# A change to a kernel

A Trainium2 kernel in raw Bass. Each change is traced through the code before it is run; then its result is given, and at the end why.

## The inputs

From the reference program:

~~~python
D_MODEL = 2048
BATCH = 1
SEQ = 512
DEPTH = 1
DEC_BATCH = 8
DEC_SEQ = 1
PAST_LEN = 2048
PAGE_SIZE = 128
HEAD_DIM = 128
N_HEADS = D_MODEL // HEAD_DIM
N_KV_HEADS = 4
KV_GROUP = N_HEADS // N_KV_HEADS
ATT_WIDTH = N_HEADS * HEAD_DIM
KV_WIDTH = N_KV_HEADS * HEAD_DIM
IDX_HEADS = 16
IDX_DIM = 128
IDX_SCALE = (IDX_HEADS * IDX_DIM) ** -0.5
TOPK_MAX = 256
Q_BLOCK = 128
POOL_WINDOWS = (2, 4, 8, 16)
POOL_GROUPS = 4
POOL_WIDTH = D_MODEL // 2
POOL_GROUP_DIM = POOL_WIDTH // POOL_GROUPS
POOL_STATE = max(POOL_WINDOWS) - 1
ROPE_THETA = 10000.0
EPS = 1e-6
IN_SIZES = (ATT_WIDTH, KV_WIDTH, KV_WIDTH, IDX_HEADS * IDX_DIM, IDX_DIM, IDX_HEADS,
            ATT_WIDTH, POOL_WIDTH, POOL_WIDTH, D_MODEL, D_MODEL)
IN_WIDTH = sum(IN_SIZES)
kernel_name = 'dsa_pool_gated_hybrid_step'
_drawn_inputs = setup_inputs
def setup_inputs(seed: int = 0) -> dict:
    key = jax.random.key(seed)
    ks = jax.random.split(key, 20)
    f = jnp.float32
    n_pages = PAST_LEN // PAGE_SIZE
    n_used = DEC_BATCH * n_pages
    n_pool = n_used + max(n_used // 4, 1)
    def nrm(k, shape, s):
        return jax.random.normal(k, shape, f) * s
    page_table = jax.random.permutation(ks[8], n_pool)[:n_used].reshape(DEC_BATCH, n_pages).astype(jnp.int32)
    return {
        'x_prompt': nrm(ks[0], (BATCH, SEQ, D_MODEL), 1.0),
        'x_sample': nrm(ks[1], (DEC_BATCH, DEC_SEQ, D_MODEL), 1.0),
        'c_prompt': nrm(ks[2], (BATCH, D_MODEL), 1.0),
        'c_sample': nrm(ks[3], (DEC_BATCH, D_MODEL), 1.0),
        'cache_k': nrm(ks[4], (DEPTH, n_pool, PAGE_SIZE, N_KV_HEADS, HEAD_DIM), 1.0),
        'cache_v': nrm(ks[5], (DEPTH, n_pool, PAGE_SIZE, N_KV_HEADS, HEAD_DIM), 1.0),
        'cache_kidx': nrm(ks[6], (DEPTH, n_pool, PAGE_SIZE, IDX_DIM), 1.0),
        'state_pool': nrm(ks[7], (DEPTH, DEC_BATCH, POOL_STATE, POOL_WIDTH), 1.0),
        'page_table': page_table,
        'g_norm': 1.0 + nrm(ks[9], (DEPTH, D_MODEL), 0.01),
        'w_ada': nrm(ks[10], (DEPTH, D_MODEL, 3 * D_MODEL), 0.5 * D_MODEL ** -0.5),
        'b_ada': nrm(ks[11], (DEPTH, 3 * D_MODEL), 0.01),
        'w_in': nrm(ks[12], (DEPTH, D_MODEL, IN_WIDTH), D_MODEL ** -0.5),
        'w_pool': nrm(ks[13], (DEPTH, POOL_GROUPS, POOL_GROUP_DIM, POOL_GROUP_DIM), POOL_GROUP_DIM ** -0.5),
        's_pool': 1.0 + nrm(ks[14], (DEPTH, POOL_WIDTH), 0.1),
        'w_a_proj': nrm(ks[15], (DEPTH, ATT_WIDTH, D_MODEL), ATT_WIDTH ** -0.5),
        'w_b_proj': nrm(ks[16], (DEPTH, POOL_WIDTH, D_MODEL), POOL_WIDTH ** -0.5),
        'w_out': nrm(ks[17], (DEPTH, D_MODEL, D_MODEL), D_MODEL ** -0.5),
        'g_final': 1.0 + nrm(ks[18], (D_MODEL,), 0.01),
    }
def setup_inputs(seed=0):
    import zlib
    import numpy as np
    out = dict(_drawn_inputs(seed))
    spreads = {}
    factors = {'g_norm': 5.916, 'b_ada': 4.969, 'g_final': 5.658}
    for name, (base, spread) in spreads.items():
        noise = np.random.default_rng([zlib.crc32(name.encode()), seed]).standard_normal(out[name].shape)
        drawn = base * np.exp(spread * noise) if base else spread * noise
        out[name] = __import__('jax').numpy.asarray(drawn.astype(out[name].dtype))
    for name, factor in factors.items():
        out[name] = (out[name] * factor).astype(out[name].dtype)
    return out
~~~

## The kernel

This version passes the check below. Parts that the changes do not touch are left out, as marked.

~~~python
from contextlib import ExitStack
import numpy as np
import concourse.bass as bass
import concourse.mybir as mybir
F32 = mybir.dt.float32
F32R = mybir.dt.float32r
BF16 = mybir.dt.bfloat16
U32 = mybir.dt.uint32
I32 = mybir.dt.int32
ALU = mybir.AluOpType
ACT = mybir.ActivationFunctionType
AX = mybir.AxisListType
# ... lines 13 to 16 left out
NB = 8
# ... lines 18 to 21 left out
PAST = 2048
PAGES = PAST // P
# ... lines 24 to 36 left out
ADA_CHUNKS = [4, 0, 5, 1, 6, 2, 7, 3]
# ... lines 38 to 51 left out
class Chain:
# ... lines 53 to 57 left out
    def step(self, ins):
        self.count(ins)
        self.eng.wait_ge(self.sem, self.at + self.k)
    at = 0
    def enter(self, i, first, per):
        self.base += self.k
        self.at = self.base + (i - first) * per
        self.k, self.per = 0, per
# ... lines 66 to 70 left out
def build(nc, t, out):
# ... lines 72 to 96 left out
    scoreS = at("scoreS", A1, [NB, PAST + 8])
# ... lines 98 to 214 left out
    ps = ctx.enter_context(nc.psum_tensor("ps", [P, 4, 512], F32))
# ... lines 216 to 226 left out
    S = sem
# ... lines 228 to 240 left out
    def _(sp):
        def load(q, p, src, first=False):
# ... lines 243 to 351 left out
        for n in range(2, 2 * 8):
# ... lines 353 to 356 left out
            c, part = divmod(n - 4, 3)
            if n >= 4 and part < 2:
                load_gate_unit(4 * c + 2 * part)
                load_gate_unit(4 * c + 2 * part + 1)
            if n >= 7 and part == 0:
# ... lines 362 to 396 left out
    def _(pool):
        def low_part(p, a, b):
            return nc.gpsimd.tensor_tensor(wlo[p][:, a:b], raw[p][:, a:b], whi[p][:, a:b].bitcast(F32), ALU.subtract)
        def lo(q, p, n=2048):
            pool.wait_ge(hi_ready[p], q + p)
            for part in range(3):
                low_part(p, part * n // 4, (part + 1) * n // 4)
# ... lines 404 to 437 left out
        pool.wait_ge(S("si_hr"), 5)
# ... lines 439 to 483 left out
    def _(act):
        def hi(q, p, first=False, n=2048):
# ... lines 486 to 546 left out
        hi(Q_A, 1, first=True)
# ... lines 548 to 555 left out
        def relu_scores(h, first=False):
# ... lines 557 to 566 left out
        relu_scores(0, first=True)
# ... lines 568 to 572 left out
        def chunk_keys(u):
            act.wait_ge(S("si_T"), u + 1)
            if u >= 4:
                act.wait_ge(S("si_qk"), u // 4)
            nc.scalar.copy(kiTc[u % 4][:].rearrange("p (c r) -> p r c", r=4),
                           ps[:, 2, :].rearrange("p (r c) -> p r c", r=4)).then_inc(S("si_ka"), 1)
        def block_relu(n, width=512):
            act.wait_ge(S("si_qk"), 2 * n + 2 if n < 4 else 9)
            if n:
                act.wait_ge(S("si_hr"), n)
# ... lines 583 to 598 left out
        def body_c(h, first=False):
# ... lines 600 to 620 left out
        body_c(0, first=True)
# ... lines 622 to 643 left out
        def merge_b(j, first=False, n=1024):
# ... lines 645 to 650 left out
        merge_b(0, first=True)
# ... lines 652 to 704 left out
        def out_squares(c, first=False, final=False):
# ... lines 706 to 730 left out
        out_squares(0, first=True)
# ... lines 732 to 735 left out
    def _(dve):
        v = nc.vector
        chain = Chain(dve, sem("dve_chain"))
        step = chain.step
# ... lines 740 to 840 left out
                           ident[0:HEADS, 0:HEADS].unsqueeze(1).broadcast_to([HEADS, NB, HEADS])))
        step(v.memset(accS[:, P:1280], 0.0))
        for b in (1, 2, 3):
            last = v.tensor_scalar(accS[:, OFF[b] + b * P:OFF[b] + (b + 1) * P], tri[:], 1e8, None, ALU.mult)
        step(last)
        def add_scores(h, first=False):
            dve.wait_ge(S("idx_relu"), h + 1)
            if not first:
                dve.wait_ge(S("idx_acc"), h)
            for b in (1, 2, 3):
                a = accS[:, OFF[b]:OFF[b] + (b + 1) * P]
                last = v.scalar_tensor_tensor(a, reluP[:, OFF[b]:OFF[b] + (b + 1) * P],
                                              wiq[:, bass.ds((b - 1) * HEADS + h, 1)], a, ALU.mult, ALU.add)
            last.then_inc(S("idx_acc"), 1)
        def index_query(i, p, first=False):
            h = 2 * i + p
            if not first:
                dve.wait_ge(S("idx_mm"), h - 1)
            rope(Q_A + 1 + i, p, N_A + 1 + i, qiT[p][:], S("qi_ready"), h + 1,
                 src=ps[:, 0:2, 0:HALF] if first and not p else None, split=qis[p])
            v.tensor_copy(qiS_rows[:, :, :, bass.ds(h, 1)],
                          qiT[p][:, SEQ:TOK].rearrange("p (r j) -> p r j", j=4).unsqueeze(3))
        dve.wait_ge(unit_done[0], Q_A + 1)
        step(v.tensor_copy(kis[:, 0, :], kiT[:, 0:SEQ]))
        step(v.tensor_tensor(kis[:, 1, :], kiT[:, 0:SEQ], kis[:, 0, :].bitcast(F32), ALU.subtract))
        index_query(0, 0, first=True)
        dve.wait_ge(S("ki_T"), 1)
        v.tensor_copy(wiq, ps[:, 3, 0:48])
        v.tensor_tensor(wiD, ps[:, 3, 48:56], own8, ALU.mult).then_inc(S("wiD_ready"), 1)
        v.tensor_copy(kistok[:], ps[0:NB, 1, 0:P])
        v.tensor_copy(kitok[:].rearrange("p t d -> p (t d)"), ps[:, 0, :]).then_inc(S("ki_tok_ready"), 1)
        dve.wait_ge(S("ki_tok_ready"), 1)
        index_query(0, 1, first=True)
        add_scores(0, first=True)
        with dve.Fori(1, 8) as i:
            chain.enter(i, 1, 4)
            index_query(i, 0)
            add_scores(2 * i - 1)
            index_query(i, 1)
            add_scores(2 * i)
        chain.leave(7)
        rounds = [(b, r) for b in (1, 2, 3) for r in range(TOPK_P // 8)]
        def prompt_round(b):
            a = accS[:, OFF[b]:OFF[b] + (b + 1) * P]
            step(v.max(max8, a))
            step(v.match_replace(a, max8, a, TAKEN))
        def kv_rows(j):
            dve.wait_ge(S("kv_T"), j + 1)
            dst = ktok if j < 4 else vtok
            c = (j % 4) * P
            v.tensor_copy(dst[:, :, c:c + P], ps[:, 0, :].rearrange("p (t d) -> p t d", d=P)
                          ).then_inc(S("kv_evac"), 1)
        def sample_quarter(n):
            dve.wait_ge(S("si_hr"), n + 1)
            v.tensor_copy(scoreS[:, 512 * n:512 * n + 512], ps[0:NB, 1, :]).then_inc(S("si_q"), 1)
        for j in range(8):
            q, p = Q_B + j // 2, j % 2
            if j in (3, 5, 7):
                sample_quarter((j - 3) // 2)
            if j < 4:
                rope(q, p, N_B + j // 2, kT[:, j, :], S("kv_ready"), j + 1)
            else:
                dve.wait_ge(unit_done[p], q + 1)
                dve.wait_ge(S("kv_T"), j - 1)
                v.tensor_copy(vS[:, j - 4, :], acc[p][:, 1, SEQ - HALF:HALF])
                v.tensor_copy(halves(vT[p][:]), accv[p]).then_inc(S("kv_ready"), 1)
            if j == 0:
                add_scores(15)
                dve.wait_ge(S("idx_acc"), 16)
            if j:
                kv_rows(j - 1)
            for b, _ in rounds[max(7 * j - 7, 0):7 * j]:
                prompt_round(b)
        kv_rows(7)
        v.tensor_copy(maskb[:, 0:P], tri[:])
        for b in (1, 2, 3):
            last = v.tensor_scalar(maskb[:, OFF[b]:OFF[b] + (b + 1) * P], accS[:, OFF[b]:OFF[b] + (b + 1) * P],
                                   -2e38, MASKED, ALU.is_gt, ALU.mult)
        step(last)
        sample_quarter(3)
# ... lines 921 to 929 stand in the diff
            v.tensor_tensor(silu_ga[:, h, 0:SEQ], ps[:, 3, :], silu_ga[:, h, 0:SEQ], ALU.mult
                            ).then_inc(S("attn_evac"), 1)
        def pt_copy(hp1):
            dve.wait_ge(S("attn_T"), hp1)
            v.tensor_copy(probT[:, 512:1024], ps[:, 1, :])
            v.tensor_copy(probT[:, 1024:1280], ps[:, 2, 0:256]).then_inc(S("pt_dve"), 1)
        def body_c(h, first=False):
# ... lines 937 to 942 stand in the diff
            step(v.max(max8[0:NB], a))
            if not first:
                pt_copy(h)
            step(v.max_index(idx8[:], max8[0:NB], a))
            chain.count(v.tensor_copy(idxS[:, bass.ds(8 * h, 8)], idx8[:]))
            step(v.match_replace(a, max8[0:NB], a, TAKEN))
            dve.wait_ge(S("ega_ready"), h + 1)
            step(v.tensor_scalar(ebuf[:], ebuf[:], 1.0, None, ALU.add))
            step(v.reciprocal(ebuf[:], ebuf[:]))
            dve.wait_ge(S("attn_qk"), h + 1)
            for b in range(4):
                bank, c = S_AT[b]
                o = ps[:, bank, c:c + (b + 1) * P]
                last = v.tensor_tensor(o, o, maskb[:, OFF[b]:OFF[b] + (b + 1) * P], ALU.add)
            step(last)
            for b in range(4):
                bank, c = S_AT[b]
                last = v.reduce_max(mxq[:, b:b + 1], ps[:, bank, c:c + (b + 1) * P], AX.X)
            step(last)
            v.tensor_scalar(nmq, mxq, -ATT_SCALE, None, ALU.mult).then_inc(S("nm_ready"), 1)
            if first:
                dve.wait_ge(S("out_front"), 6 * 16)
            v.tensor_tensor(halves(silu_ga[:, h, :]), accv[1], halves(ebuf[:]), ALU.mult).then_inc(acc_free[1], 1)
            dve.wait_ge(acc_free[1], N_C + h + 1)
            v.tensor_copy(sgaS[:, h, :], silu_ga[:, h, SEQ:TOK]).then_inc(S("sga_ready"), 1)
            if not first:
                evac(h - 1, h)
            dve.wait_ge(S("exp_done"), h + 1)
            step(v.reciprocal(rq, sumq))
            for b in range(4):
# ... lines 973 to 979 stand in the diff
            chain.enter(h, 1, 10)
            body_c(h)
        chain.leave(HEADS - 1)
        pt_copy(HEADS)
        evac(HEADS - 1, HEADS)
        dve.wait_ge(S("attn_evac"), HEADS)
        dve.wait_ge(S("att_stored"), HEADS * 16)
        v.memset(ub[0][:, 0:16], 0.0)
        v.memset(ub[1][:, 0:16], 0.0).then_inc(S("front_done"), 1)
        dve.wait_ge(S("front_done"), 1)
        for g, w in enumerate(WINDOWS):
            for p in range(2):
                j = 2 * g + p
                dve.wait_ge(unit_done[p], Q_D + 2 * g + 1)
                if j >= 2:
                    dve.wait_ge(S("u_T"), j - 1)
                v.tensor_copy(ub[p][:, 16:16 + HALF], acc[p][:, 0, 0:HALF])
                v.tensor_copy(ub[p][:, 16 + HALF:16 + SEQ], acc[p][:, 1, 0:SEQ - HALF])
                v.tensor_copy(ext[p][:, :, 15:16], acc[p][:, 1, SEQ - HALF:HALF].unsqueeze(2)).then_inc(acc_free[p], 1)
                dve.wait_ge(S("state_T"), j + 1)
                v.tensor_copy(ext[p][:, :, 0:STATE],
                              ps[:, p, 0:NB * STATE].rearrange("p (b s) -> p b s", s=STATE)).then_inc(S("u_ready"), 1)
                dve.wait_ge(S("u_ready"), j + 1)
                src, s = ub[p], 1
                n = 0
                while s < w:
                    step(v.tensor_tensor(win[n % 2][:, 2 * s - 1:], src[:, 2 * s - 1:], src[:, s - 1:16 + SEQ - s],
                                         ALU.add))
                    src, s, n = win[n % 2], 2 * s, n + 1
                if j >= 2:
                    dve.wait_ge(S("mix_mm"), 2 * g)
                r = win[n % 2]
                step(v.tensor_tensor(r[:, 0:16], src[:, 16:32], rcnt[:, 16 * g:16 * g + 16], ALU.mult))
                v.tensor_tensor(pooled[:, p, 0:16], r[:, 0:16], ub[p][:, 16:32], ALU.subtract)
                v.scalar_tensor_tensor(pooled[:, p, 16:SEQ], src[:, 32:16 + SEQ], 1.0 / w, ub[p][:, 32:16 + SEQ],
                                       ALU.mult, ALU.subtract)
                step(v.tensor_reduce(wsum8[:], ext[p][:, :, 16 - w:16], AX.X, ALU.add))
                v.scalar_tensor_tensor(pooled[:, p, SEQ:TOK], wsum8[:], 1.0 / w, ext[p][:, :, 15], ALU.mult,
                                       ALU.subtract).then_inc(S("pooled_ready"), 1)
                if j >= 2 and p == 0:
                    dve.wait_ge(S("out_pool"), 16 * (2 * g + 1))
                dve.wait_ge(S("u_T"), j + 1)
                v.tensor_copy(pstage[:, p * P:(p + 1) * P], ps[0:STATE, p, 128:256])
                v.tensor_copy(sstage[:, p * P:(p + 1) * P], ps[0:NB, p, 256:384]).then_inc(S("u_tok_ready"), 1)
            for p in range(2):
                j = 2 * g + p
                dve.wait_ge(S("egb_ready"), j + 1)
                step(v.tensor_scalar(e_back[:], e_back[:], 1.0, None, ALU.add))
                step(v.reciprocal(e_back[:], e_back[:]))
                if j:
                    dve.wait_ge(S("pool_hi_ready"), j)
                v.tensor_tensor(halves(e_back[:]), accv[p], halves(e_back[:]), ALU.mult).then_inc(acc_free[p], 1)
                dve.wait_ge(acc_free[p], N_D + 2 * g + 2)
                dve.wait_ge(S("mix_mm"), j + 1)
                v.scalar_tensor_tensor(halves(s_back[:]), ps[:, 2:4, 0:HALF], spT[:, j:j + 1], halves(e_back[:]),
                                       ALU.mult, ALU.mult).then_inc(S("pg_ready"), 1)
                dve.wait_ge(S("pool_hi_ready"), j + 1)
                dve.wait_ge(S("pg_ready"), j + 1)
                v.tensor_tensor(pool_lo[:, j, :], s_back[:], pool_hi[:, j, :].bitcast(F32), ALU.subtract
                                ).then_inc(S("pool_ready"), 1)
        dve.wait_ge(S("out_pool"), 9 * 16)
        with dve.Fori(0, KT) as j:
            a = scoreS[:, 0:PAST + 1]
            chain.enter(j, 0, 5)
            step(v.max(max8[0:NB], a))
            dve.wait_ge(acc_free[0], N_E + j + 1)
            chain.count(v.tensor_scalar(e_back[:], e_back[:], 1.0, None, ALU.add))
            step(v.max_index(idx8[:], max8[0:NB], a))
            v.reciprocal(s_back[:], e_back[:]).then_inc(S("smb_ready"), 1)
            chain.count(v.tensor_copy(idxS[:, bass.ds(8 * j + 128, 8)], idx8[:]))
            step(v.match_replace(a, max8[0:NB], a, TAKEN))
            dve.wait_ge(S("smb_ready"), j + 1)
            dve.wait_ge(unit_done[1], Q_E + j + 1)
            v.tensor_tensor(halves(big2[:, j, :]), accv[1], halves(s_back[:]), ALU.mult).then_inc(acc_free[1], 1)
        chain.leave(KT)
        r = [rowf[:, n, :] for n in range(6)]
        def positions():
            dve.wait_ge(S("pt_landed"), 16)
            step(v.tensor_copy(ptf[:], pti[:]))
            step(v.tensor_copy(r[0], idxS[:]))
            v.tensor_scalar(r[3], r[0], float(PAST), 1e6, ALU.is_ge, ALU.mult)
# ... lines 1061 to 1122 left out
        for j in range(KT):
# ... lines 1124 to 1136 left out
            c, part = divmod(j - 3, 3)
            if j >= 3 and part == 1 and c < 4:
# ... lines 1139 to 1142 left out
            if j >= 3 and part == 2 and c < 4:
# ... lines 1144 to 1208 left out
        with dve.Fori(1, 3) as c:
            chain.enter(c, 1, 1)
            later_rows(c)
            times_g(c, (0, 4, 1, 2, 3))
        chain.leave(2)
        later_rows(3, final=True)
    @block.tensor
    def _(pe):
# ... lines 1217 to 1275 left out
        def mod_columns(c):
# ... lines 1277 to 1279 left out
            part, g = divmod(ADA_CHUNKS[c], 4)
            if g >= 2:
                pe.wait_ge(S("H_ready"), 4 * g - 7)
            for m in range(4):
                last = mm(modT[g][:, part, m, :], modb[c % 2][:, m * P:(m + 1) * P], sum4, start=True, stop=True)
# ... lines 1285 to 1353 left out
            for b in (1, 2, 3):
                tr(ps[:, 3, (b - 1) * 16:b * 16], wiT[:, b * P:(b + 1) * P], ident[0:HEADS, 0:HEADS])
            mm(ps[:, 3, 48:56], eye8[:], wiT[:, SEQ:TOK], start=True, stop=True)
            tr(ps[0:NB, 1, 0:P], kiT[:, SEQ:TOK], ident[:])
            for b in range(4):
                last = tr(ps[:, 0, b * P:(b + 1) * P], kiT[:, b * P:(b + 1) * P], ident[:])
            last.then_inc(S("ki_T"), 1)
        def first_score(part):
            if part == 0:
                key_columns()
            if part == 2:
                pe.wait_ge(S("ki_tok_ready"), 1)
                score(0, 0)
        tile(Q_A + 2, 0, N_A + 2, between=first_score, free=False)
        score(1, 1)
        tile(Q_A + 2, 1, N_A + 2)
        score(2, 0)
        with pe.Fori(2, 8) as i:
            tile(Q_A + 1 + i, 0, N_A + 1 + i)
            score(2 * i - 1, 1)
            tile(Q_A + 1 + i, 1, N_A + 1 + i)
            score(2 * i, 0)
        def kv_transpose(j):
            pe.wait_ge(S("kv_ready"), j + 1)
            if j:
                pe.wait_ge(S("kv_evac"), j)
            src = kT[:, j, :] if j < 4 else vT[j % 2][:]
            for b in range(4):
                last = tr(ps[:, 0, b * P:(b + 1) * P], src[:, b * P:(b + 1) * P], ident[:])
            last.then_inc(S("kv_T"), 1)
        def chunk_transpose(u):
            pe.wait_ge(S(f"kib_landed{u % 3}"), 16 * (u // 3 + 1))
            if u:
                pe.wait_ge(S("si_ka"), u)
            for r in range(4):
                last = tr(ps[:, 2, r * P:(r + 1) * P], kib[u % 3][:, r * P:(r + 1) * P], ident[:])
            last.then_inc(S("si_T"), 1)
        def round_scores(k):
            n, r = divmod(k, 2)
            pe.wait_ge(S("si_ka"), 4 * k + 4)
            if r == 0 and n:
                pe.wait_ge(S("si_relu"), n)
            for j in range(4):
                last = mm(ps[32 * j:32 * j + 32, 3, :], qiS[:, 128 * r + 32 * j:128 * r + 32 * j + 32], kiTc[j][:],
                          start=(r == 0), stop=(r == 1))
            last.then_inc(S("si_qk"), 1)
        def block_sum(n, width=512):
            pe.wait_ge(S("si_relu"), n + 1)
            if n:
                pe.wait_ge(S("si_q"), n)
            mm(ps[0:NB, 1, 0:width], wiD, reluS[:, 0:width], start=True, stop=True).then_inc(S("si_hr"), 1)
        def chunk_stages(u):
            if u == 0:
                pe.wait_ge(S("idx_relu"), HEADS)
                pe.wait_ge(S("wiD_ready"), 1)
            if u and u % 4 == 0:
                round_scores(u // 4 - 1)
            if u > 8 and u % 8 == 1:
                block_sum(u // 8 - 1)
            if u < CHUNKS:
                chunk_transpose(u)
        for j in range(8):
            if j >= 6:
                pe.wait_ge(S("kv_ready"), j - 1)
            tile(Q_B + j // 2, j % 2, N_B + j // 2, free=j < 6,
                 between=(lambda s: chunk_stages(4 * j - 4 + s)) if j else None)
            if j == 0:
                score(15, 1)
            else:
                kv_transpose(j - 1)
        tile(Q_C, 0, N_C, between=lambda s: chunk_stages(CHUNKS - 4 + s))
        def index_rest(part):
            if part == 0:
                chunk_stages(CHUNKS)
                kv_transpose(7)
            if part == 1:
                chunk_stages(CHUNKS + 1)
                pe.wait_ge(S("si_relu"), 4)
                for r in range(2):
                    for j in range(4):
# ... lines 1434 to 1446 stand in the diff
            for (qb, kb), n in PT_AT.items():
                last = tr(ps[:, n // 4, (n % 4) * P:(n % 4 + 1) * P],
                          prob[:, OFF[qb] + kb * P:OFF[qb] + (kb + 1) * P], ident[:])
            last.then_inc(S("attn_T"), 1)
        def values(hp1):
            pe.wait_ge(S("pt_act"), hp1)
            pe.wait_ge(S("pt_dve"), hp1)
            pe.wait_ge(S("vcur_ready"), hp1)
            for kb in range(4):
                n = PT_AT[kb, kb]
                last = mm(ps[:, 3, kb * P:512], vcur[:, kb, :], probT[:, n * P:(n + 4 - kb) * P],
                          start=(kb == 0), stop=(kb == 3))
            last.then_inc(S("attn_pv"), 1)
        def logits(h):
            pe.wait_ge(S("q_ready"), h + 1)
            for b in range(4):
                bank, c = S_AT[b]
                o = ps[:, bank, c:c + (b + 1) * P]
                last = mm(o, qT[:, b * P:(b + 1) * P],
                          kT[:].rearrange("p k n -> p (k n)")[:, bass.ds((h // 4) * TOK, (b + 1) * P)]
                          if not isinstance(h, int) else kT[:, h // 4, 0:(b + 1) * P], start=True, stop=True)
            last.then_inc(S("attn_qk"), 1)
        pe.wait_ge(S("kv_ready"), 8)
        tile(Q_C, 1, N_C, between=index_rest)
        pe.wait_ge(S("stok_ready"), 1)
        logits(0)
        with pe.Fori(1, HEADS) as h:
            tile(Q_C + h, 0, N_C + h)
            transpose_prob(h)
            tile(Q_C + h, 1, N_C + h)
            values(h)
            logits(h)
        tile(Q_D, 0, N_D)
        transpose_prob(HEADS)
        def last_rows(j):
            p = j % 2
            pe.wait_ge(S("u_ready"), j + 1)
            tr(ps[0:STATE, p, 128:256], ub[p][:, 16 + SEQ - STATE:16 + SEQ], ident[:])
            tr(ps[0:NB, p, 256:384], ext[p][:, :, 15], ident[:]).then_inc(S("u_T"), 1)
        for g in range(4):
            q = Q_D + 2 * g
            for p in range(2):
                j = 2 * g + p
                if j >= 2:
                    tile(q, p, N_D + 2 * g)
                if j == 0:
                    tile(q, 1, N_D, between=lambda part: values(HEADS) if part == 0 else None)
                    pe.wait_ge(S("pool_landed"), 32)
                    pe.wait_ge(S("attn_evac"), HEADS)
                if j >= 2:
                    pe.wait_ge(S("u_tok_ready"), j - 1)
                tr(ps[:, p, 0:NB * STATE], state[:, j * P:(j + 1) * P], ident[0:120, 0:120]).then_inc(S("state_T"), 1)
                if p:
                    last_rows(j - 1)
            for p in range(2):
                j = 2 * g + p
                tile(q + 1, p, N_D + 2 * g + 1)
                if p == 0:
                    last_rows(j + 1)
                pe.wait_ge(S("pooled_ready"), 2 * g + 2)
                if j:
                    pe.wait_ge(S("pg_ready"), j)
                for a in range(2):
                    for c in range(2):
                        last = mm(ps[:, 2 + a, 0:HALF], wpool[:, g, c, p * P:(p + 1) * P],
                                  pooled[:, c, a * HALF:(a + 1) * HALF], start=(c == 0), stop=(c == 1))
                last.then_inc(S("mix_mm"), 1)
        tile(Q_E, 0, N_E, early=1)
        pe.wait_ge(S("pool_ready"), 8)
        tile(Q_E, 1, N_E, kt=8, hi_=pool_hi, lo_=pool_lo)
        with pe.Fori(1, KT) as j:
            tile(Q_E + j, 0, N_E + j, early=j + 1)
            tile(Q_E + j, 1, N_E + j, kt=8, hi_=pool_hi, lo_=pool_lo)
        def row_numbers():
            pe.wait_ge(S("rowf_ready"), 1)
            for hf in range(2):
                last = tr(ps[:, 3, hf * NB:(hf + 1) * NB], rowf[:, 5, hf * P:(hf + 1) * P], ident[0:NB, 0:NB])
            last.then_inc(S("rowf_T"), 1)
        def keys_T(b):
            pe.wait_ge(ksel_landed[b % 2], 32 * (b // 2 + 1))
            for kv in range(KVH):
                for hf in range(2):
                    last = tr(ps[:, kv // 2, (kv % 2) * 256 + hf * P:(kv % 2) * 256 + (hf + 1) * P],
                              ksel[b % 2][:, hf, kv * P:(kv + 1) * P], ident[:])
            last.then_inc(S("sa_T"), 1)
        def sample_logits(b):
            pe.wait_ge(S("sa_ka"), b + 1)
            pe.wait_ge(S("sa_kd"), b + 1)
            for kv in range(KVH):
                last = mm(ps[32 * kv:32 * kv + 32, 2, 0:256], qSm[:, 64 * b + 16 * kv:64 * b + 16 * kv + 32],
                          kselT[:, kv, :], start=True, stop=True)
            last.then_inc(S("sa_qk"), 1)
        def sample_prob_T(b):
            pe.wait_ge(S("sa_prob"), b + 1)
            for hf in range(2):
                last = tr(ps[:, 2, 256 + hf * P:256 + (hf + 1) * P], pS[:, hf * P:(hf + 1) * P], ident[:])
            last.then_inc(S("sa_pT"), 1)
        def sample_values(b):
            pe.wait_ge(S("sa_pst"), b + 1)
            pe.wait_ge(vsel_landed[b % 2], 32 * (b // 2 + 1))
            if b:
                pe.wait_ge(S("sa_o"), b)
                pe.wait_ge(S("attS_ready"), b)
            else:
                pe.wait_ge(S("rows_ready"), 1)
            for hf in range(2):
                for kv in range(KVH):
                    last = mm(ps[32 * kv:32 * kv + 32, 3, 64:192], pST[:, 16 * hf + 4 * kv:16 * hf + 4 * kv + 32],
# ... lines 1555 to 1559 left out
        def sample_steps(n, part):
            if part == 1 and n == 4:
                row_numbers()
            if part == 1 and 0 <= n - 6 < NB:
                sample_prob_T(n - 6)
            if part == 2 and 0 <= n - 6 < NB:
                sample_values(n - 6)
            if part == 2 and 0 <= n - 5 < NB:
                keys_T(n - 5)
            if part == 3 and 0 <= n - 6 < NB:
                sample_columns(n - 6)
            if part == 3 and 0 <= n - 5 < NB:
                sample_logits(n - 5)
        tile(Q_F1, 0, N_F1, hi_first=True)
        for n in range(1, 2 * (Q_F2 - Q_F1)):
            tile(Q_F1 + n // 2, n % 2, N_F1 + n // 2, between=lambda part: sample_steps(n, part), spent=(n == 15))
# ... lines 1576 to 1590 left out
        def gate_steps(n, quarter_done):
            c, part = divmod(n - 3, 3)
            if n < 3 or c >= 4:
                return
            if part < 2 and quarter_done in (1, 3):
                gate_product(4 * c + 2 * part + quarter_done // 2)
            if part == 2 and quarter_done == 1:
                gate_sum(c)
        tile(Q_F2, 0, N_F2, parts=S("att_split"))
        for n in range(1, 2 * 8):
            tile(Q_F2 + n // 2, n % 2, N_F2 + n // 2, between=lambda part: gate_steps(n, part), spent=(n == 15))
# ... lines 1602 to 1604 left out
        def out_chunk(c, first=False, final=False):
# ... lines 1606 to 1647 left out
        out_chunk(0, first=True)
# ... lines 1649 to 1659 left out
def shape_constants():
    pos = np.concatenate([np.arange(SEQ), np.full(NB, PAST)]).astype(np.float32)
# ... lines 1662 to 1687 left out
~~~

## The check

Each version is built for the chip and then run in the instruction-level simulator with its race detector on. The run must end, and the outputs must be finite and agree with the reference within bounds. A version can fail by a data race, a semaphore race, a deadlock, NaN or inf, wrong values, a read of memory that it has not written, or a refusal by the build. The simulator fills memory that was never written with NaN and refuses most reads of bytes that still belong to an earlier tile.

## Change 1, to the kernel above

~~~diff
--- before.py
+++ after.py
@@ -921,9 +921,8 @@
         dve.wait_ge(S("stok_T"), 1)
         v.tensor_copy(stok[:, 0, :], ps[0:NB, 0, :])
         v.tensor_copy(stok[:, 1, :], ps[0:NB, 2, :]).then_inc(S("stok_ready"), 1)
-        dve.wait_ge(S("si_hr"), 5)
-        step(v.tensor_copy(scoreS[:, PAST:PAST + 1], ps[0:NB, 1, 0:1]))
         step(v.memset(qSm[:], 0.0))
+        dve.wait_ge(S("si_qk"), 8)
         def evac(h, hp1):
             dve.wait_ge(S("attn_pv"), hp1)
             dve.wait_ge(S("sga_ready"), hp1)
@@ -937,6 +936,9 @@
             q = Q_C + h
             rope(q, 0, N_C + h, qT[:], S("q_ready"), h + 1)
             kv = h // 4
+            if first:
+                dve.wait_ge(S("si_hr"), 5)
+                step(v.tensor_copy(scoreS[:, PAST:PAST + 1], ps[0:NB, 1, 0:1]))
             a = scoreS[:, 0:PAST + 1]
             chain.count(v.tensor_copy(qSm[:, 0:512].rearrange("p (b x) -> p b x", x=64)[:, :, bass.ds(kv * 12 + h, 1)],
                                       qT[:, SEQ:TOK].unsqueeze(2)))
@@ -973,7 +975,7 @@
                 a = prob[:, OFF[b]:OFF[b] + (b + 1) * P]
                 last = v.tensor_scalar(a, a, rq[:, b:b + 1], None, ALU.mult)
             last.then_inc(S("prob_ready"), 1)
-        chain.enter(0, 0, 10)
+        chain.enter(0, 0, 11)
         body_c(0, first=True)
         chain.leave(1)
         with dve.Fori(1, HEADS) as h:
@@ -1434,13 +1436,13 @@
                         last = mm(ps[32 * j:32 * j + 32, 3, 0:1], qiS[:, 128 * r + 32 * j:128 * r + 32 * j + 32],
                                   kiT[:, SEQ + 4 * r + j:SEQ + 4 * r + j + 1], start=(r == 0), stop=(r == 1))
                 last.then_inc(S("si_qk"), 1)
-            if part == 2:
                 pe.wait_ge(S("kv_evac"), 8)
                 for kv in range(KVH):
                     tr(ps[0:NB, 0, kv * P:(kv + 1) * P], kT[:, kv, SEQ:TOK], ident[:])
                 for kv in range(KVH):
                     last = tr(ps[0:NB, 2, kv * P:(kv + 1) * P], vS[:, kv, :], ident[:])
                 last.then_inc(S("stok_T"), 1)
+            if part == 2:
                 block_sum(4, width=1)
         def transpose_prob(hp1):
             pe.wait_ge(S("prob_ready"), hp1)
~~~

### Trace

1. The hunks in order.
 - DVE prologue: `wait_ge(S("si_hr"), 5)` and the copy of `ps[0:NB, 1, 0:1]` into `scoreS[:, PAST:PAST+1]` leave. `step(memset(qSm))` stays, followed by a new `wait_ge(S("si_qk"), 8)`.
 - `body_c`: with `first`, the `si_hr` wait and that copy now come after `rope(... S("q_ready"), h + 1)`.
 - `chain.enter(0, 0, 10)` becomes 11.
 - PE `index_rest`: the `kv_evac` wait, eight transposes into banks 0 and 2 and the `stok_T` increment move from part 2 to part 1. `block_sum(4)` stays in part 2.

2. Chain count for head 0. Counted: the qSm copy, `max`, `max_index`, the idxS copy, `match_replace`, `tensor_scalar` +1.0, `reciprocal`, the last mask add, the last `reduce_max` and `reciprocal(rq)`, which is 10. The moved `step` makes 11, matching the new argument. The later loop keeps 10.

3. Does PE/DVE progress hold? In part 0, `kv_transpose(7)` brings kv_T to 8. In part 1, `chunk_stages(33)` runs `block_sum(3)`, taking si_hr to 4 (CHUNKS taken as 32, eight rounds of four). PE then issues the current-token scores, taking si_qk to 9, and waits for kv_evac 8. DVE `kv_rows(7)` needs only kv_T 8, so that opens. `sample_quarter(3)` needs si_hr 4, already issued, and gives si_q 4. DVE then waits stok_T, which part 1 signals. In part 2, `block_sum(4)` needs si_relu 5 (ACT, after si_qk 9 and si_hr 4) and si_q 4. No printed wait forms a cycle.

4. The new si_qk wait: the printed increments are PE's, eight from rounds and one in `index_rest`. PE matmuls complete in program order, and stok_T follows the ninth, so value 8 is already reached. This wait adds no ordering.

5. Banks 0 and 2 for the earlier transposes. Bank 0 was read last by `kv_rows(7)`, covered by kv_evac 8. Bank 2 was read last by ACT `chunk_keys(31)`. `round_scores(7)` in part 0 waits si_ka 32, so those reads are over. Both banks are free.

6. The memset of qSm formerly followed si_hr 5. It now follows stok_T, hence after all printed PE reads of `qiS`, but not after `block_sum(4)` or the last `block_relu`. Whether qSm shares bytes with `reluS` lies in left-out lines, so nothing rests on this.

7. Is the score column complete before `max`? DVE waits si_hr 5, copies, and `step` waits for completion before `a` is read. si_hr 5 also implies si_q 4, so quarter 3 is in place. This part is sound.

8. Who next writes bank 1 after DVE's moved read? PE order is: `block_sum(4)` in part 2, the rest of `tile(Q_C, 1)`, `wait_ge(S("stok_ready"), 1)`, then `logits(0)` with `wait_ge(S("q_ready"), 1)`. `logits` writes `ps[:, bank, c:c+(b+1)*P]` from `S_AT`. That table is left out, but widths 128, 256, 384 and 512 total 1280 columns, which needs at least three banks. Bank 3 is excluded: in the loop `values(h)` writes bank 3 and `logits(h)` follows at once, before DVE's `evac` reads bank 3. The destinations are therefore banks 0, 1 and 2, all partitions, and bank 1 is included.

9. What orders that write after the DVE read? Before the change, DVE copied bank 1 and stepped before `rope` raised q_ready, so q_ready 1 covered the read. Now `rope` raises q_ready to 1, then DVE waits si_hr 5 and reads `ps[0:NB, 1, 0:1]`. stok_ready was raised earlier still. Both waits of `logits(0)` can pass before the copy starts. Could the tile supply an edge? The waits inside `tile` are left out, but DVE's next printed frees after the copy, such as `acc_free[1]`, come after `attn_qk` 1, which `logits(0)` itself produces. A wait on those would hang, so they cannot be the edge.

10. Does elapsed time help? The remaining matmuls of the tile make a late copy unlikely in time, but they are no semaphore edge. The PSUM page of the Trainium skill says a TensorE write and a VectorE read on one bank and quadrant must be guarded by a semaphore; both touch partitions 0–31 of bank 1.

11. Weighing: progress, chain counts and the transposes hold. The unordered pair is DVE's late bank 1 read against `logits(0)`. The forecast is that the race detector reports it before any value comparison. The remaining doubt is the unseen `S_AT` and `tile`.

Verdict before the run: it fails with a data race (chance of passing: 8 in 100).

### Result

The version failed with a data race.

~~~text
PsumBankConflict: PSUM bank conflict (core 0): DVE READ(ps) and the earlier PE WRITE(ps) both use PSUM bank 5, partitions 0-31, and nothing orders them: the earlier instruction is PE instruction #3236 and engine DVE is only synchronized with PE instructions through #3210.
Prior Instruction I-6467 :  PE Matmult out=[dt.float32@ps_set+512:[[2048, 128], [1, 256]]] in=[dt.float32@kT_100_set:[[2080, 128], [1, 256]], dt.float32@qiT0_95_set+128:[[520, 128], [1, 128]]] start_tensor_calc=True stop_tensor_calc=True tile_size=(128, 128) tile_position=(0, 0) 
Current Instruction I-2797 : DVE TensorCopy wait:S[si_hr]>=5 out=[dt.float32@scoreS_64_set+2048:[[2056, 8], [1, 1]]] in=[dt.float32@ps_set+512:[[2048, 8], [1, 1]]]  update:S[dve_chain]++1
~~~

## Trying a fix

Step 9 found this fault: DVE's `TensorCopy`, waiting `si_hr` >= 5, reads bank 5 (`ps` bank 1) while PE #3236, a `logits(0)` matmul, is unordered with it; DVE knows PE only through #3210. PE needs an edge from the copy: a fifth `si_q` increment, awaited before `logits(0)`.

~~~diff
--- before.py
+++ after.py
@@ -939,5 +939,6 @@
             if first:
                 dve.wait_ge(S("si_hr"), 5)
-                step(v.tensor_copy(scoreS[:, PAST:PAST + 1], ps[0:NB, 1, 0:1]))
+                v.tensor_copy(scoreS[:, PAST:PAST + 1], ps[0:NB, 1, 0:1]).then_inc(S("si_q"), 1)
+                dve.wait_ge(S("si_q"), 5)
             a = scoreS[:, 0:PAST + 1]
             chain.count(v.tensor_copy(qSm[:, 0:512].rearrange("p (b x) -> p b x", x=64)[:, :, bass.ds(kv * 12 + h, 1)],
@@ -976,5 +977,5 @@
                 last = v.tensor_scalar(a, a, rq[:, b:b + 1], None, ALU.mult)
             last.then_inc(S("prob_ready"), 1)
-        chain.enter(0, 0, 11)
+        chain.enter(0, 0, 10)
         body_c(0, first=True)
         chain.leave(1)
@@ -1472,4 +1473,5 @@
         tile(Q_C, 1, N_C, between=index_rest)
         pe.wait_ge(S("stok_ready"), 1)
+        pe.wait_ge(S("si_q"), 5)
         logits(0)
         with pe.Fori(1, HEADS) as h:
~~~

PE now starts `logits(0)` only after the copy has completed, and DVE's own wait keeps `max` behind it. The copy leaves the chain, so head 0 counts 10 again. The fifth increment follows `block_sum(4)`, whose wait counted four, and that matmul precedes the new PE wait, so no cycle or semaphore race shows. The remaining risk is a hidden conflict from the earlier `qSm` memset or a left-out use of `si_q`; passing is likely. Chance of passing: 85 in 100.

The patched version passed the check.

The run confirms that the added edge clears the report with every hunk in place; no hunk was tested alone, and the patched version was not run on a chip. The patch cures the fault and keeps the change: the copy stays after `rope`, the eight transposes in part 1. It gives up only the overlap of the copy with `logits(0)`.

## Why change 1 failed

The deciding rule is the one on the Trainium skill's PSUM page: a TensorE write and a VectorE read of one bank and quadrant need a semaphore between them. Before the change the copy stood ahead of `body_c`, and `step` waited for its completion before `rope` raised `q_ready`, so the PE wait in `logits(0)` covered the read.

That page describes a collision error and wrong data on overlap, and a late copy would read a logit. A chip is exposed too; not run.

The trace in hindsight. The forecast was right. Steps 8 and 9 decided it, and both hold. Step 8 inferred the banks without the left-out `S_AT`; the message settles that bank 1 is a target. Step 9's doubt about unseen waits in `tile` is settled too: the message names the PE write as the earlier access, and a PE wait for the copy would have held that write back. The same fact weakens step 10's guess that a late copy was unlikely in time. Step 6 left open whether `qSm` shares bytes with `reluS`; the patched version keeps the earlier memset and raised no report, so the checker saw no unordered access there, but whether the two share bytes stays open. The trace named no second fault, and the run showed none.

To carry over. When a PSUM read is moved past the instruction whose semaphore admits another engine's next write to that bank and quadrant, check that some wait ahead of that write still follows the read's completion. An earlier `wait_ge` on the reader's side orders only the producer, not the later overwrite.
